# A change to a kernel

A Trainium2 kernel in Tile. Each change is traced through the code before it is run; then its result is given, and at the end why.

## The inputs

From the reference program:

~~~python
D_MODEL = 1024
BATCH = 1
SEQ = 256
DEPTH = 2
MLA_HEADS = 8
MLA_NOPE_DIM = 64
MLA_ROPE_DIM = 32
MLA_V_DIM = 64
MLA_Q_LORA = 256
MLA_KV_LORA = 128
ROPE_THETA = 10000.0
FOX_HEADS = 8
FOX_HEAD_DIM = 64
Q_BLOCK = 128
D_FF = 3584
N_EXPERTS = 8
TOP_K = 2
RMS_EPS = 1e-6
MLA_WIDTH = MLA_HEADS * MLA_V_DIM
FOX_WIDTH = FOX_HEADS * FOX_HEAD_DIM
MLA_QK_DIM = MLA_NOPE_DIM + MLA_ROPE_DIM
IN_WIDTHS = (MLA_Q_LORA, MLA_KV_LORA, MLA_ROPE_DIM, FOX_WIDTH, FOX_WIDTH, FOX_WIDTH, FOX_HEADS, D_MODEL, D_MODEL)
IN_COLS = sum(IN_WIDTHS)
N_DENSE = (DEPTH + 1) // 2
N_MOE = DEPTH // 2
kernel_name = "hybrid_mla_fox_gated_moe_adaln"
_drawn_inputs = setup_inputs
def setup_inputs(seed: int = 0) -> dict:
    key = jax.random.key(seed)
    ks = iter(jax.random.split(key, 40))
    def nrm(shape, scale):
        return jax.random.normal(next(ks), shape, jnp.float32) * scale
    def gain(shape):
        return 1.0 + nrm(shape, 0.02)
    x = nrm((BATCH, SEQ, D_MODEL), 1.0)
    c = nrm((BATCH, D_MODEL), 1.0)
    offsets = jax.random.randint(next(ks), (BATCH, 1), 0, 2048, dtype=jnp.int32)
    positions = offsets + jnp.arange(SEQ, dtype=jnp.int32)[None, :]
    return {
        "x": x,
        "c": c,
        "positions": positions,
        "ada_w": nrm((DEPTH, 2, D_MODEL, 3 * D_MODEL), 0.5 * D_MODEL ** -0.5),
        "ada_b": nrm((DEPTH, 2, 3 * D_MODEL), 0.02),
        "norm_mix_g": gain((DEPTH, D_MODEL)),
        "norm_ffn_g": gain((DEPTH, D_MODEL)),
        "w_in": nrm((DEPTH, D_MODEL, IN_COLS), D_MODEL ** -0.5),
        "b_forget": jax.random.uniform(next(ks), (DEPTH, FOX_HEADS), jnp.float32, 1.0, 4.0),
        "q_norm_g": gain((DEPTH, MLA_Q_LORA)),
        "w_uq": nrm((DEPTH, MLA_Q_LORA, MLA_HEADS * MLA_QK_DIM), MLA_Q_LORA ** -0.5),
        "kv_norm_g": gain((DEPTH, MLA_KV_LORA)),
        "w_ukv": nrm((DEPTH, MLA_KV_LORA, MLA_HEADS * (MLA_NOPE_DIM + MLA_V_DIM)), MLA_KV_LORA ** -0.5),
        "w_branch_mla": nrm((DEPTH, MLA_WIDTH, D_MODEL), MLA_WIDTH ** -0.5),
        "w_branch_fox": nrm((DEPTH, FOX_WIDTH, D_MODEL), FOX_WIDTH ** -0.5),
        "w_out": nrm((DEPTH, D_MODEL, D_MODEL), D_MODEL ** -0.5),
        "dense_w_gate": nrm((N_DENSE, D_MODEL, D_FF), D_MODEL ** -0.5),
        "dense_w_up": nrm((N_DENSE, D_MODEL, D_FF), D_MODEL ** -0.5),
        "dense_w_down": nrm((N_DENSE, D_FF, D_MODEL), D_FF ** -0.5),
        "moe_w_router": nrm((N_MOE, D_MODEL, N_EXPERTS), D_MODEL ** -0.5),
        "moe_w_gate": nrm((N_MOE, N_EXPERTS, D_MODEL, D_FF), D_MODEL ** -0.5),
        "moe_w_up": nrm((N_MOE, N_EXPERTS, D_MODEL, D_FF), D_MODEL ** -0.5),
        "moe_w_down": nrm((N_MOE, N_EXPERTS, D_FF, D_MODEL), D_FF ** -0.5),
        "final_norm_g": gain((D_MODEL,)),
    }
def setup_inputs(seed=0):
    import zlib
    import numpy as np
    out = dict(_drawn_inputs(seed))
    spreads = {}
    factors = {'norm_mix_g': 8.0,
     'norm_ffn_g': 3.563,
     'q_norm_g': 8.0,
     'kv_norm_g': 8.0,
     'final_norm_g': 2.908}
    for name, (base, spread) in spreads.items():
        noise = np.random.default_rng([zlib.crc32(name.encode()), seed]).standard_normal(out[name].shape)
        drawn = base * np.exp(spread * noise) if base else spread * noise
        out[name] = __import__('jax').numpy.asarray(drawn.astype(out[name].dtype))
    for name, factor in factors.items():
        out[name] = (out[name] * factor).astype(out[name].dtype)
    return out
~~~

## The kernel

This version passes the check below. Parts that the changes do not touch are left out, as marked.

~~~python
from contextlib import ExitStack, contextmanager
import concourse.bass as bass
import concourse.tile as tile
from concourse import mybir
from concourse._compat import with_exitstack
F32 = mybir.dt.float32
F32R = mybir.dt.float32r
BF16 = mybir.dt.bfloat16
I32 = mybir.dt.int32
AF = mybir.ActivationFunctionType
OP = mybir.AluOpType
AX = mybir.AxisListType
P = 128
D = 1024
KT = D // P
# ... lines 16 to 21 left out
NE = 8
# ... lines 23 to 63 left out
):
# ... lines 65 to 67 left out
    wp = ctx.enter_context(tc.tile_pool(name="wp", bufs=1))
    sm = ctx.enter_context(tc.tile_pool(name="sm", bufs=2))
    ps = ctx.enter_context(tc.tile_pool(name="ps", bufs=1, space=PSUM))
    dr = ctx.enter_context(tc.tile_pool(name="dr", bufs=1, space=bass.MemoryType.DRAM))
    def pA():
        return ps.tile([P, 512], F32, tag="A", name="pA", bufs=4)
    def pB():
        return ps.tile([P, 512], F32, tag="B", name="pB", bufs=4)
# ... lines 76 to 95 left out
    class Stream:
        def __init__(self):
# ... lines 98 to 104 left out
            self.slots = [(wp, "raw", RAW_BUFS)] * RAW_BUFS
# ... lines 106 to 117 left out
        def dma(self, once=None):
# ... lines 119 to 122 left out
            ch["once"] = once is not None
            pool, tag, bufs = once or self.slots[self.turn % len(self.slots)]
            self.turn += once is None
            t = pool.tile([P, 2048], F32, tag=tag, name="raw", bufs=bufs)
# ... lines 127 to 137 left out
        def widen(self, pool, n, once):
            self.dma((once, "once", 1))
            k = self.turn % len(self.slots)
            more = [(pool, "rawx", n)] * n + [(wp, t, HL_BUFS) for t in ("hi", "lo") for _ in range(HL_BUFS)]
            self.slots = more + self.slots[k:] + self.slots[:k]
            self.turn = 0
            for _ in more:
                self.dma()
        def raw(self):
            self.nr += 1
            return self.raws[self.nr - 1]["tile"]
        def refill(self, n):
            for ch in self.raws[self.nr - n:self.nr]:
                if not ch["once"]:
                    self.dma()
        def step(self, after=None):
            with ExitStack() as order:
                for ins in self.gates if after is None else after:
                    order.enter_context(tc.issue_after(ins))
                rest = self.step_()
            if after is not None:
# ... lines 159 to 163 left out
        def step_(self):
            ch, it, last = self.items[self.ni]
            self.ni += 1
            raw = ch["tile"]
            if isinstance(it, Work):
                it.fn(raw)
            else:
                hi = wp.tile([P, 2048], F32R, tag="hi", name="hi", bufs=HL_BUFS)
                lo = wp.tile([P, 2048], F32R, tag="lo", name="lo", bufs=HL_BUFS)
                if it.zero is not None:
                    nc.gpsimd.memset(it.zero(hi).bitcast(F32), 0.0)
                    nc.gpsimd.memset(it.zero(lo).bitcast(F32), 0.0)
                for dst, src in it.parts:
                    act(dst(hi), src(raw), AF.Copy)
                self.out.append((hi, lo))
            def rest():
                if not isinstance(it, Work):
                    for dst, src in it.parts:
                        tt(dst(lo), src(raw), dst(hi), op=OP.subtract)
# ... lines 183 to 197 left out
        def late_pe(self):
            for h in self.held:
                h[2] = pA()
                h[3](h[2], h[0])
        def late_dve(self):
            for a, take, p, _ in self.held:
                take(p)
            self.held = []
        def pop(self):
            self.run_deferred()
            self.popped += 1
            while len(self.out) < self.popped + HL_BUFS - 1 and self.ni < len(self.items):
                self.step()
            return self.out[self.popped - 1]
    W = Stream()
    full = lambda n=2048: (lambda t: t[:, :n])
    grid = lambda n, k=KT, a=0, b=None: (
        lambda t: t[:, :k * n].rearrange("p (k f) -> p k f", f=n)[:, :, a:n if b is None else b])
    rows = lambda w: w.rearrange("(k p) f -> p k f", p=P)
    def chunk_ws(w, a, n=256):
        W.chunk([(grid(n, w.shape[0] // P), rows(w[:, a:a + n]))], [Unit([(full(w.shape[0] // P * n),) * 2])])
    def chunk_wm(w, a):
        for h in range(2):
            W.chunk([(grid(512, 4), rows(w[512 * h:512 * h + 512, a:a + 512]))], [Unit([(full(),) * 2])])
    def chunk_rows(w, r):
        for h in range(2):
            W.chunk([(grid(D, 2), rows(w[r + 256 * h:r + 256 * h + 256, :]))], [Unit([(full(),) * 2])])
    def chunk_block(e, a, w, k):
        for r in range(0, D, k * P):
            for m in (moe_w_gate, moe_w_up):
                W.chunk([(grid(2 * w, k), rows(m[0, e][r:r + k * P, a:a + 2 * w]))], [])
    def chunk_down(e, a, w, k):
        for r in range(a, a + 2 * w, 2 * P):
            W.chunk([(grid(D, 2), rows(moe_w_down[0, e][r:r + 2 * P, :]))], [])
    def chunk_in_a(l):
        chunk_ws(w_in[l], 0)
        raw_a = lambda a, b: grid(160, KT, a, b)
        raw_f = lambda t: t[:, KT * 160:KT * 168].rearrange("p (k f) -> p k f", f=8)
        dst = lambda a, b: grid(256, KT, a, b)
# ... lines 237 to 239 left out
        W.chunk([(raw_a(0, 160), rows(w_in[l][:, 256:416])), (raw_f, rows(w_in[l][:, 1952:1960]))],
                [Unit(parts, zero=dst(136, 160))])
    def chunk_lora(l):
        raw_q = lambda a, b: (lambda t: t[:, :1536].rearrange("p (k h f) -> p k h f", k=2, h=H)[:, :, :, a:b])
        dst = lambda a, b: (lambda t: t[:].rearrange("p (k h f) -> p k h f", k=2, h=H)[:, :, :, a:b])
        W.chunk([(grid(768, 2), rows(w_uq[l]))],
                [Unit([(dst(0, 96), raw_q(0, 96)), (dst(96, 112), raw_q(80, 96)), (dst(112, 128), raw_q(64, 80))])])
        W.chunk([(full(1024), w_ukv[l])],
                [Unit([(lambda t, b=b: t[:, b * 512:b * 512 + 512].rearrange("p (h f) -> p h f", f=HD),
                        grid(P, H, b * HD, b * HD + HD)) for b in range(2)])])
    def chunk_ada(l, i, j, fn):
        for h in range(2):
            W.chunk([(grid(512, 4), rows(ada_w[l, i][512 * h:512 * h + 512, j * 512:j * 512 + 512]))],
                    [Work(lambda raw, h=h: fn(raw, h))])
# ... lines 254 to 289 left out
    pt = pA()
    nc.tensor.transpose(pt[:, 0:8], cr, ident[:8, :8])
    sc = cst.tile([P, KT], F32, name="sc")
    act(sc, pt[:, 0:8], AF.Silu)
    mod = [[cst.tile([P, 24], F32, name=f"mod{l}{i}") for i in range(2)] for l in range(DEPTH)]
    gsc = [[cst.tile([P, KT], F32, name=f"gsc{l}{i}") for i in range(2)] for l in range(DEPTH)]
    gate_b = {}
    accs = {}
    def ada_acc(raw, h):
        w3 = grid(512, 4)(raw)
# ... lines 300 to 313 left out
    def ada_cols(l, i, j, a):
        p = pA()
# ... lines 316 to 325 left out
    def ada_first(l, i, j):
        def fn(raw, h):
            if h == 0:
                ada_acc(raw, h)
                return
            p = pA()
            w3 = grid(512, 4)(raw)
# ... lines 333 to 341 left out
    def ada_fn(l, i, j):
        def fn(raw, h):
            a = ada_acc(raw, h)
            if h == 1:
                W.defer(2, lambda: ada_cols(l, i, j, a))
        return fn
    def ada_bcast_fn(l, i, j):
        def fn(raw, h):
            a = ada_acc(raw, h)
# ... lines 351 to 353 left out
            if h == 1:
                W.hold(a, take, lambda p, a_: mm(p, ones, a_, start=True, stop=True))
# ... lines 356 to 402 left out
    STEPS = [(e + a, i) for e in range(0, NE, 2) for i in range(len(BLOCKS)) for a in range(2)]
# ... lines 404 to 409 left out
    W.prime()
# ... lines 411 to 419 left out
    def rope_tables(pool):
        ang = pool.tile([P, S], F32, tag="yh0", name="ang")
        kk = pool.tile([P, S], F32, tag="yl0", name="kk")
        nc.vector.tensor_copy(kk, posi)
        ts(ang, kk, invc, None, op0=OP.mult)
        ts(kk, ang, 1.0 / TWO_PI, None, op0=OP.mult)
        ts(kk, kk, MAGIC, None, op0=OP.add)
        ts(kk, kk, -MAGIC, None, op0=OP.add)
        for cc in (C1, C2, C3):
            stt(ang, kk, -cc, ang, op0=OP.mult, op1=OP.add)
        ts(ang, ang, 3.1415925, -3.1415925, op0=OP.min, op1=OP.max)
        act(kk, ang, AF.Sin, scale=0.5)
        act(trig[:, 2, :], ang, AF.Sin)
        tt(kk, kk, kk, op=OP.mult)
        ts(trig[:, 0, :], kk, -2.0, 1.0, op0=OP.mult, op1=OP.add)
# ... lines 435 to 437 left out
    xT = xp.tile([P, KT, S], F32, tag="xT", name="xT")
    for g in range(4):
        p = pA()
# ... lines 441 to 446 left out
    sqr = wp.tile([P, 2048], F32R, tag="hi", name="hi", bufs=HL_BUFS)
# ... lines 448 to 453 left out
    class Sums:
# ... lines 455 to 458 left out
        def add(self, k):
            sq = sm.tile([P, S], F32, tag="sq", name="sq", bufs=3)
            self.sq_ins = act(sq, xT[:, k, :], AF.Square).ins
            if k in self.direct:
                if k == self.direct[-1] and self.t is not None and k - 1 in self.direct:
                    self.part(self.t, False, False)
                    self.t = None
                self.part(sq, k == self.direct[0], k == self.direct[-1] and self.t is None)
            elif self.t is None:
# ... lines 468 to 478 left out
    def warm(n):
        if n:
            p = pB()
            for _ in range(n):
                mm(p[:, 0:P], ones, ones, start=True, stop=True)
    def norm_of(sums, between=None, cols=True, first=None):
        if first is None:
            with in_order(ENG.PE):
                if sums.t is not None:
# ... lines 488 to 493 left out
        if between is not None:
# ... lines 495 to 534 left out
    def modulate(l, i, pss):
        _, r = norm_of(pss, W.late_pe) if isinstance(pss, Sums) else pss
        hh = hl.tile([P, KT, S], F32R, tag="hh", name="hh")
        hL = hl.tile([P, KT, S], F32R, tag="hl", name="hL")
# ... lines 539 to 542 left out
        with in_order(ENG.DVE, ENG.Activation):
            first(0)
            for k in range(KT):
                a = act(hh[:, k, :], us[k], AF.Identity, bias=mod[l][i][:, k:k + 1])
                if k + 1 < KT:
                    first(k + 1)
                v = stt(hL[:, k, :], us[k], mod[l][i][:, k:k + 1], hh[:, k, :], op0=OP.add, op1=OP.subtract)
                if k == (GK if l + i else GK0):
                    W.gates = [a.ins, v.ins]
        W.late_dve()
# ... lines 553 to 561 left out
    def unit_ws(o, u, xh, xl, kts=KT, n=256, m0=0):
# ... lines 563 to 568 left out
    def two_ws(hh, hL):
        u = [W.pop() for _ in range(2)]
        p = [pA() for _ in range(2)]
        for k in range(KT):
            for i in range(2):
                h3, l3 = [a[:].rearrange("p (k f) -> p k f", f=256) for a in u[i]]
                for m in range(2):
                    f = slice(m * P, m * P + P)
                    ws3(p[i][:, m * S:m * S + S], h3[:, k, f], l3[:, k, f], hh[:, k, :], hL[:, k, :],
                        k == 0 and m == 0, k == KT - 1 and m == 1, skip_group_check=True)
        return p
    def mixer(l, pss, router=None):
        with tc.tile_pool(name=f"me{l}", bufs=1, reuse_waits="tile") as me, \
# ... lines 582 to 609 left out
            def f_proj(dst, half, scale):
                p = pA()
                unit_ws(p, W.pop(), hh, hL)
# ... lines 613 to 639 left out
            uq = W.pop()
            qh = uq[0][:].rearrange("p (k h f) -> p k h f", k=2, h=H)
            ql = uq[1][:].rearrange("p (k h f) -> p k h f", k=2, h=H)
            for h2 in range(4):
                p = pA()
# ... lines 645 to 652 left out
            ukv = W.pop()
            for g in range(2):
                p = pA()
# ... lines 656 to 664 left out
            for t in range(NT):
                p = pA()
# ... lines 667 to 679 left out
            def att_s(j):
                b, g = divmod(j, H // 2)
                ps_ = [pB() for _ in range(2)]
# ... lines 683 to 721 left out
            def att_v(j):
                b, g = divmod(j, H // 2)
                v = (vm, vf)[b]
                p = pA()
                two = [(64 * a, slice(128 * g + 64 * a, 128 * g + 64 * a + 64), st.pop(2 * j + a)) for a in range(2)]
                for o, f, pt_ in two:
                    mm(p[o:o + 64, 0:S], v[:, 0, f], pt_[:, 0:S], start=True, stop=False)
                for o, f, pt_ in two:
# ... lines 730 to 732 left out
            def filler():
                pv = [pA() for _ in range(NT)]
                for half in range(2):
                    u = W.pop()
                    for t in range(NT):
                        for k in range(4):
                            kk2 = 4 * half + k
                            wm3(pv[t], u[0][:, k * 512:k * 512 + 512], u[1][:, k * 512:k * 512 + 512],
                                hh[:, kk2, t * P:t * P + P], hL[:, kk2, t * P:t * P + P], kk2 == 0, kk2 == KT - 1)
# ... lines 742 to 745 left out
                for g in range(8):
                    p = pA()
                    unit_ws(p, W.pop(), hh, hL)
                    if g % 4 == 0:
                        sg[g // 4] = mx.tile([P, KT, S], F32, tag=("qT", "kT")[g // 4], name="sg")
# ... lines 751 to 762 left out
            for _ in fill:
# ... lines 764 to 766 left out
            mh = hl.tile([P, KT, S], F32R, tag="hh", name="mh")
            ml = hl.tile([P, KT, S], F32R, tag="hl", name="ml")
            for half in range(2):
                pp = []
                for b in range(2):
                    u = W.pop()
                    for g in range(2):
                        p = pA()
# ... lines 775 to 786 left out
            for g in range(4):
                p = pA()
                unit_ws(p, W.pop(), mh, ml)
                for a in range(2):
# ... lines 791 to 794 left out
                    if router is not None and m < 6:
                        router(m)
            return pss
    def dense(pss):
        with tc.tile_pool(name="ff", bufs=2, reuse_waits="tile") as fp:
            hh, hL = modulate(0, 1, pss)
            yp = [pB() for _ in range(4)]
            def down(prev, u, first, last):
                ah, al = prev
                h3 = u[0][:].rearrange("p (a f) -> p a f", f=D)
                l3 = u[1][:].rearrange("p (a f) -> p a f", f=D)
                for a in range(2):
                    for m in range(KT):
# ... lines 808 to 813 left out
            for i in range(14):
                if i == 0:
                    pg, pu = two_ws(hh, hL)
                else:
                    pg, pu = pA(), pA()
                    unit_ws(pg, W.pop(), hh, hL)
                sl = fp.tile([P, 512], F32, tag="sl", name="sl")
                act(sl, pg, AF.Silu)
                if i > 0:
                    unit_ws(pu, W.pop(), hh, hL)
                tt(sl, sl, pu, op=OP.mult)
                ah = fp.tile([P, 2, S], F32R, tag="ah", name="ah", bufs=4)
                al = fp.tile([P, 2, S], F32R, tag="al", name="al", bufs=4)
                sl3 = sl[:].rearrange("p (a s) -> p a s", a=2)
                act(ah, sl3, AF.Copy)
                tt(al, sl3, ah, op=OP.subtract)
                q.append((ah, al))
                if (i >= 2 and i % 2 == 0) or i == 13:
                    for _ in range(2):
                        down(q.pop(0), W.pop(), nd == 0, nd == 13)
                        nd += 1
            pss2 = Sums((1, 3, 5, 7))
            for m in range(KT):
                stt(xT[:, m, :], yp[m // 2][:, (m % 2) * S:(m % 2) * S + S], mod[0][1][:, 16 + m:17 + m], xT[:, m, :],
                    op0=OP.mult, op1=OP.add)
                pss2.add(m)
            return pss2
    def moe(l, pss):
        with tc.tile_pool(name="mo", bufs=1, reuse_waits="tile") as mo, \
                tc.tile_pool(name="mv", bufs=2, reuse_waits="tile") as mv, \
                tc.tile_pool(name="rx", bufs=1, reuse_waits="tile") as rx, ExitStack() as late:
            once = tc.tile_pool(name="once", bufs=1, reuse_waits="tile")
            W.widen(rx, RAWX_BUFS, once.__enter__())
            mt = None
            h1 = mo.tile([P, NT, D], F32R, tag="h1", name="h1")
            h2 = mo.tile([P, NT, D], F32R, tag="h2", name="h2")
            XG = {}
            OHM = {}
            def onehot(e):
                oh = mv.tile([P, NT, 2 * P], F32R, tag="oh", name="oh", bufs=1)
                for t in range(NT):
                    for a in range(2):
                        ts(oh[:, t, a * P:a * P + P], slot, rank[:, t, e + a:e + a + 1], None, op0=OP.is_equal)
                OHM[e] = oh
            def modulated(p, xg, k, n):
                g_, s_ = gsc[l][1][:, k:k + 1], mod[l][1][:, k:k + 1]
                if k in MD:
                    ts(xg[:, k, 0:n], p, g_, s_, op0=OP.mult, op1=OP.add)
                else:
                    act(xg[:, k, 0:n], p, AF.Identity, scale=g_, bias=s_)
            def gather(e, ks=range(KT), bank=pB):
                oh = OHM[e]
                if e not in XG:
                    XG[e] = mv.tile([P, KT, 2 * P], F32, tag="xg", name="xg", bufs=1)
                for k in ks:
                    p = bank()
                    n = 0
                    for hp in (h1, h2):
                        for t in range(NT):
                            mm(p[:, 0:S], hp[:, t, k * P:k * P + P], oh[:, t, :], start=(n == 0), stop=(n == 3))
                            n += 1
                    modulated(p[:, 0:S], XG[e], k, S)
            cPE, cAD = {}, {}
            def count(e):
                load = lambda *engines: nc.values_load(cnt[0:1, e:e + 1], engines=list(engines), min_val=0, max_val=S)
                cPE[e] = load(ENG.PE)
                cAD[e] = load(ENG.Activation, ENG.DVE)
            def more(cs, e, fn):
                with tc.If(cs[e] > S0):
                    with in_order(ENG.PE):
                        fn(0)
                        with tc.If(cs[e] > S0 + SG):
                            with in_order(ENG.PE):
                                fn(1)
            def unit(st, ahead=()):
                e, w, nk, (G, U) = st["e"], st["w"], st["nk"], st["p"][:2]
                xg, o = XG[e - e % 2], (e % 2) * P
                two = [W.raw() for _ in range(2)]
                for kk in range(nk):
                    k = st["k"]
                    for raw, bank in zip(two, (G, U)):
                        for c in range(2):
                            w0 = (2 * kk + c) * w
                            mm(bank[64 * c:64 * c + 64, 0:w], xg[:, k, o:o + S0], raw[:, w0:w0 + w],
                               start=k == 0, stop=k == KT - 1)
                    st["raw"].append((k, kk, two))
# ... lines 900 to 917 stand in the diff
                                q = 64 * (m ^ g) + 32 * c
# ... lines 919 to 925 stand in the diff
                e, w, p = st["e"], st["w"], st["p"]
                sl = sm.tile([P, 512], F32, tag="acc", name="sl")
                act(sl[:, 0:w], p[0][:, 0:w], AF.Silu)
                tt(sl[:, 0:w], sl[:, 0:w], p[1][:, 0:w], op=OP.mult)
                st["sl"] = sl
            def gated_more(st):
                e, w, p = st["e"], st["w"], st["p"]
                sg = sm.tile([P, 512], F32, tag="acc", name="sg")
                def fn(g):
                    a, b = slice(64 * g, 64 * g + 64), slice(64 - 64 * g, 128 - 64 * g)
                    act(sg[b, 0:w], p[2 + g][a, 0:w], AF.Silu)
                    tt(am[e % 2][a, 0:w], sg[b, 0:w], p[2 + g][b, 0:w], op=OP.mult)
                more(cAD, e, fn)
            def trans(st):
                n = st["w"] // P
                p = pA()
                for k in range(n):
                    nc.tensor.transpose(p[:, k * P:k * P + P], st["sl"][:, k * P:k * P + P], ident)
                at = mt.tile([P, 512], F32, tag="at", name="at")[:].rearrange("p (a s) -> p a s", s=P)
                nc.scalar.copy(at[:, 0:n, :], p[:, 0:n * P].rearrange("p (a s) -> p a s", s=P))
                st["at"] = at
            def turn_more(st):
                for k in range(st["w"] // P):
                    nc.tensor.transpose(st["pm"][:, k * P:k * P + P], am[st["e"] % 2][:, k * P:k * P + P], ident)
            def copy_more(st):
                n = st["w"] // P
                with tc.If(cAD[st["e"]] > S0):
                    nc.scalar.copy(atm[:, 0:n, :], st["pm"][:, 0:n * P].rearrange("p (a s) -> p a s", s=P))
            Y = {}
            def down(st, first, last, ahead=()):
                e, n, at = st["e"], st["w"] // P, st["at"]
                if first:
                    Y[e] = [pB() for _ in range(2)]
                y, ym = Y[e]
                todo = []
                for h in range(n):
                    raw = W.raw()
                    for i in range(2):
                        c, f = divmod(2 * h + i, n)
                        a, z = first and h == i == 0, last and h == n - 1 and i == 1
                        for d in range(2):
                            mm(y[64 * d:64 * d + 64, :], at[:, f, 64 * c:64 * c + 64],
                               raw[:, i * D + 512 * d:i * D + 512 * d + 512], start=a, stop=z)
                        todo.append((raw, i, c, f, a, z))
                    if h < len(ahead):
                        ahead[h]()
                def fn(g):
                    for raw, i, c, f, a, z in todo:
                        for d in range(4):
                            mm(ym[32 * d:32 * d + 32, S * g:S * g + S],
                               atm[:, f, 64 * g + 32 * c:64 * g + 32 * c + 32],
                               raw[:, i * D + S * d:i * D + S * d + S], start=a and g == 0, stop=z,
                               skip_group_check=True)
                more(cPE, e, fn)
                W.refill(n)
            xp_ = {}
            def split1(t, g):
                act(h1[:, t, g * 512:g * 512 + 512], xp_[t, g], AF.Copy, scale=rc[:, t:t + 1])
            def split2(t, g):
                o = slice(g * 512, g * 512 + 512)
                stt(h2[:, t, o], xp_[t, g], rc[:, t:t + 1], h1[:, t, o], op0=OP.mult, op1=OP.subtract)
            def between():
                for k in (6, 7):
                    router(k)
                lgs = sm.tile([P, S], F32, tag="u", name="lgs", bufs=2)
                nc.scalar.copy(lgs[0:8], pl[0:8, 0:S])
                for t in range(NT):
                    for g in range(2):
                        p = pA()
                        for k in range(4):
                            nc.tensor.transpose(p[:, k * P:k * P + P], xT[:, 4 * g + k, t * P:t * P + P], ident)
                        xp_[t, g] = p
                    nc.tensor.transpose(pt[:, 8 * t:8 * t + 8], lgs[0:8, t * P:t * P + P], ident[:8, :8])
            pl = rl[0]
            pt = pl[:, S:S + 24]
            L = mo.tile([P, NT, NE], F32, tag="L", name="L")
            with in_order(ENG.PE, ENG.Activation, ENG.DVE):
                rc, pm = norm_of(pss, between, cols=False)
                for t in range(NT):
                    stt(L[:, t, :], pt[:, 8 * t:8 * t + 8], rc[:, t:t + 1], tb, op0=OP.mult, op1=OP.add)
                order = [(t, g) for g in range(2) for t in range(NT)]
                for o in order:
                    split1(*o)
                x2 = xp.tile([P, NT, D], F32, tag="xT", name="x2")
                def keep(t, g):
                    nc.scalar.copy(x2[:, t, g * 512:g * 512 + 512], xp_[t, g])
                finish, weigh = routing(mo, L, pm)
                split2(0, 0)
                keep(0, 0)
                finish()
                onehot(0)
                for o in order[1:]:
                    split2(*o)
                keep(*order[1])
                gather(0, range(4))
                st = block(0, BLOCKS[0])
                unit(st, [lambda k=k: gather(0, (k,)) for k in range(4, KT)])
                for o in order[2:]:
                    keep(*o)
            am = [mv.tile([P, 512], F32, tag="am", name="am") for _ in range(2)]
            for a in am:
                nc.gpsimd.memset(a, 0.0)
            yv = mv.tile([P, D], F32, tag="yv", name="yv", bufs=1)
            nc.gpsimd.memset(yv[S0:P, :], 0.0)
            OHT = {}
            def onehot_t(e, dt=F32R):
                oh = OHM[e - e % 2]
                a = e % 2
                p = pA()
                for t in range(NT):
                    mm(p[:, t * P:t * P + P], oh[:, t, a * P:a * P + P], idr, start=True, stop=True)
                o = mt.tile([P, S], dt, tag="oht", name="oht")
                nc.scalar.copy(o, p[:, 0:S])
                OHT[e] = o
            def scatter(e, o, g, *vs):
                f = slice(g * 512, g * 512 + 512)
                for t in range(NT):
                    p = pA()
                    for n, v in enumerate(vs):
                        mm(p, o[:, t * P:t * P + P], v, start=n == 0, stop=n == len(vs) - 1)
                    stt(x2[:, t, f], p, comb[:, t, e:e + 1], x2[:, t, f], op0=OP.mult, op1=OP.add)
            def rows_of(e):
                y, ym = Y.pop(e)
                for d in range(2):
                    a, f = slice(64 * d, 64 * d + 64), slice(512 * d, 512 * d + 512)
                    tt(yv[0:S0, f], y[a, :], gate_b["g"][a, f], op=OP.mult)
                def fn(g):
                    for d in range(4):
                        a, f = slice(32 * d, 32 * d + 32), slice(S * d, S * d + S)
                        tt(yv[S0 + SG * g:S0 + SG * g + SG, f], ym[a, S * g:S * g + S], gate_b["g"][a, f], op=OP.mult)
                more(cAD, e, fn)
            def rows_split(g):
                f = slice(g * 512, g * 512 + 512)
                yh = mv.tile([P, 512], F32R, tag="yh", name="yh", bufs=1)
                yl = mv.tile([P, 512], F32R, tag="yl", name="yl", bufs=1)
                nc.scalar.copy(yh, yv[:, f])
# ... lines 1062 to 1068 stand in the diff
            done = []
            with in_order(ENG.PE):
                count(0)
                for n, (e, i) in enumerate(STEPS):
# ... lines 1073 to 1078 stand in the diff
                    if n == 1:
                        trans(done[0])
                    rows = n - 1 if n > 2 and STEPS[n - 1][1] == 0 else None
                    if rows is not None:
                        er = STEPS[n - 1][0] - 2
                        scatter(er, OHT[er], 0, *vs)
                        vs = rows_split(1)
# ... lines 1086 to 1101 stand in the diff
                        mt = late.enter_context(tc.tile_pool(name="mt", bufs=2, reuse_waits="tile"))
                        atm = mt.tile([P, 4, P], F32, tag="atm", name="atm", bufs=1)
                    if n == 1:
                        weigh()
                    ahead = []
                    if i == len(BLOCKS) - 1 and e % 2 == 1 and e + 1 < NE:
                        onehot(e + 1)
                        ahead = [lambda k=k: gather(e + 1, (k, k + 1), pA) for k in range(0, KT, 2)]
                    if prev is not None:
                        down(prev, i == 1, i == 0, ahead)
                    if i == 2:
                        onehot_t(e, F32R if e + 1 < NE else F32)
                    if n > 0:
                        trans(st)
                    if rows is not None:
                        scatter(er, OHT.pop(er), 1, *vs)
                    done.append(st)
                    if i == 0 and n > 1:
                        rows_of(e - 2)
                        vs = rows_split(0)
# ... lines 1122 to 1127 stand in the diff
                    for g in range(2):
                        vs = rows_split(g) if e < NE - 1 else (yv[:, g * 512:g * 512 + 512],)
                        scatter(e, OHT[e], g, *vs)
            overflow(mo, mv, mt, h1, h2, modulated, scatter, yv)
            fs = mo.tile([P, NT, 4], F32, tag="fs", name="fs")
            junk = [mt.tile([P, 512], F32, tag="at", name="junk") for _ in range(2)]
            h = [slice(g * 512, g * 512 + 512) for g in range(2)]
            with in_order(ENG.DVE, ENG.Activation):
                act(fs[:, 0, 3:4], x2[:, 0, 0:1], AF.Sqrt, scale=0.0, bias=ones[:, 0:1])
                act(junk[0], x2[:, 0, h[0]], AF.Square, accum_out=fs[:, 0, 0:1])
                for t, g in ((1, 0), (1, 1), (0, 1)):
                    stt(junk[1], x2[:, t, h[g]], 1.0, x2[:, t, h[g]], op0=OP.mult, op1=OP.mult,
                        accum_out=fs[:, t, g:g + 1])
                tt(fs[:, :, 2], fs[:, :, 0], fs[:, :, 1], op=OP.add)
                act(fs[:, :, 2], fs[:, :, 2], AF.Sqrt, bias=epsc, scale=1.0 / D)
                tt(x2[:, 1, h[0]], x2[:, 1, h[0]], gfin[:, h[0]], op=OP.mult)
                nc.vector.reciprocal(fs[:, :, 3], fs[:, :, 2])
                stt(x2[:, 0, h[0]], x2[:, 0, h[0]], fs[:, 0, 3:4], gfin[:, h[0]], op0=OP.mult, op1=OP.mult)
                nc.sync.dma_start(out[0, 0:P, h[0]], x2[:, 0, h[0]])
                act(x2[:, 1, h[0]], x2[:, 1, h[0]], AF.Copy, scale=fs[:, 1, 3:4])
                nc.scalar.dma_start(out[0, P:2 * P, h[0]], x2[:, 1, h[0]])
                for t in range(NT):
                    stt(x2[:, t, h[1]], x2[:, t, h[1]], fs[:, t, 3:4], gfin[:, h[1]], op0=OP.mult, op1=OP.mult)
                    nc.sync.dma_start(out[0, t * P:t * P + P, h[1]], x2[:, t, h[1]])
    rank = cst.tile([P, NT, NE], F32, name="rank")
    comb = cst.tile([P, NT, NE], F32, name="comb")
    ovf = cst.tile([1, 1], I32, name="ovf")
    cnt = cst.tile([1, NE], I32, name="cnt")
    slot = cst.tile([P, P], F32, name="slot")
    nc.gpsimd.iota(slot, pattern=[[1, P]], base=0, channel_multiplier=0, allow_small_or_imprecise_dtypes=True)
    before = cst.tile([P, NT, NE, NE], F32, name="before")
    nc.gpsimd.iota(before, pattern=[[0, NT], [-1, NE], [1, NE]], base=0, channel_multiplier=0,
                   allow_small_or_imprecise_dtypes=True)
    ts(before, before, 0.0, 1.0, op0=OP.is_ge, op1=OP.add)
    idr = cst.tile([P, P], F32R, name="idr")
    nc.scalar.activation(idr, ident, AF.Copy)
    tri = cst.tile([P, P], BF16, name="tri")
    ts(tri, jp, 0.0, None, op0=OP.is_gt)
    onb = cst.tile([P, P], BF16, name="onb")
    nc.vector.memset(onb, 1.0)
    wr = cst.tile([P, KT, NE], F32, name="wr")
    tb = cst.tile([P, NE], F32, name="tb")
    gate_b["g"] = cst.tile([P, D], F32, name="gateb")
    gate_b["b"] = gate_b["g"]
    def routing(mo, L, p):
        tag = lambda n, w=NE, dt=F32: mo.tile([P, NT, w], dt, tag=n, name=n)
        four = lambda n: sm.tile([P, NT, NE, NE], F32, tag="sq", name=n, bufs=3)
        gt, ge = four("rgt"), four("rge")
        lo_ = L[:].rearrange("p t (o e) -> p t o e", o=1).to_broadcast([P, NT, NE, NE])
        le_ = L[:].rearrange("p t (e o) -> p t e o", o=1).to_broadcast([P, NT, NE, NE])
        tt(gt, lo_, le_, op=OP.is_gt)
        tt(ge, lo_, le_, op=OP.is_ge)
        tt(gt, gt, ge, op=OP.add)
        tt(gt, gt, before, op=OP.is_ge)
        n = tag("rn")
        nc.vector.tensor_reduce(n, gt, axis=AX.X, op=OP.add)
        msk = tag("msk", NE, BF16)
        ts(msk, n, 2.0, None, op0=OP.is_lt)
        mm(p[:, 0:8], tri, msk[:, 0, :], start=True, stop=True)
        mm(p[:, 8:16], onb, msk[:, 0, :], start=True, stop=False)
        mm(p[:, 8:16], tri, msk[:, 1, :], start=False, stop=True)
        mm(p[:, 16:24], onb, msk[:, 0, :], start=True, stop=False)
        mm(p[:, 16:24], onb, msk[:, 1, :], start=False, stop=True)
        a = tag("rd")
        most = mo.tile([P, 16], F32, tag="most", name="most")[:, 0:1]
        ts(a, msk, -1000.0, 1000.0, op0=OP.mult, op1=OP.add)
        def finish():
            tt(rank, a, p[:, 0:16].rearrange("p (t e) -> p t e", t=NT), op=OP.add)
            nc.vector.tensor_reduce(most, p[:, 16:24], axis=AX.X, op=OP.max)
            nc.vector.tensor_copy(cnt, p[0:1, 16:24])
        def weigh():
            m = tag("rm", 2)
            bc = lambda i: m[:, :, i:i + 1].to_broadcast([P, NT, NE])
            nc.vector.tensor_reduce(m[:, :, 0:1], L, axis=AX.X, op=OP.max)
            tt(comb, L, bc(0), op=OP.subtract)
            act(comb, comb, AF.Exp)
            tt(comb, comb, msk, op=OP.mult)
            nc.vector.tensor_reduce(m[:, :, 1:2], comb, axis=AX.X, op=OP.add)
            nc.vector.reciprocal(m[:, :, 1:2], m[:, :, 1:2])
            tt(comb, comb, bc(1), op=OP.mult)
            nc.vector.tensor_copy(ovf, most[0:1])
        return finish, weigh
    def overflow(mo, mv, mt, h1, h2, modulated, scatter, yv):
        most = nc.values_load(ovf[0:1, 0:1], min_val=0, max_val=S)
        with tc.If(most > P):
            with tc.For_i(0, NE, 1) as i:
# ... lines 1214 to 1216 left out
                def weights(src, k):
                    t = wp.tile([P, 2048], F32, tag="raw", name="raw", bufs=RAW_BUFS)
                    nc.sync.dma_start(t[:].rearrange("p (k f) -> p k f", k=k), rows(src))
                    return t
                oh = mv.tile([P, NT, 2 * P], F32R, tag="oh", name="oh", bufs=1)
# ... lines 1222 to 1225 left out
                xg = mv.tile([P, KT, 2 * P], F32, tag="xg", name="xg", bufs=1)
# ... lines 1227 to 1243 left out
                y = [pB() for _ in range(2)]
                for j in range(7):
                    gu = []
                    for w in (wg, wu):
                        p = pA()
                        for half in range(2):
                            u = weights(w[512 * half:512 * half + 512, j * 512:j * 512 + 512], 4)
                            for k in range(4):
                                kk2 = 4 * half + k
                                mm(p, xg[:, kk2, 0:P], u[:, k * 512:k * 512 + 512], start=kk2 == 0, stop=kk2 == KT - 1)
# ... lines 1254 to 1260 left out
                    at = mt.tile([P, 512], F32, tag="at", name="at")[:].rearrange("p (a s) -> p a s", s=P)
# ... lines 1262 to 1275 left out
                for tab in (rank, comb):
                    mvd = mo.tile([P, NT, NE], F32, tag="mvd", name="mvd")
                    nc.vector.tensor_copy(mvd[:, :, 0:NE - 1], tab[:, :, 1:NE])
                    nc.vector.tensor_copy(tab[:, :, 0:NE - 1], mvd[:, :, 0:NE - 1])
    pss = norm_of(None, first=xsum)
    for n in range(10):
        W.step()
        if n == 3:
            warm(WD)
        if n == 0:
            pt = pA()
            nc.tensor.transpose(pt[:, 0:128], prm, ident)
            nc.scalar.copy(prmc, pt[:, 0:128])
    pt = pA()
# ... lines 1290 to 1292 left out
    with tc.issue_after(W.gates[0]):
        nc.scalar.dma_start(wr, moe_w_router[0].rearrange("(k p) e -> p k e", p=P))
    with tc.issue_after(W.gates[0]):
# ... lines 1296 to 1298 left out
    def router(k):
        if k == 0:
            rl.append(pB())
            for n in range(KT):
                mm(rl[0][:, S + 16:S + 24], mod[1][1][:, n:n + 1].to_broadcast([P, P]), wr[:, n, :], start=(n == 0),
                   stop=(n == KT - 1))
# ... lines 1305 to 1307 left out
        mm(rl[0][0:8, 0:S], wr[:, k, :], u, start=(k == 0), stop=(k == KT - 1))
# ... lines 1309 to 1336 left out
~~~

## The check

Each version is built for the chip and then run in the instruction-level simulator with its race detector on. The run must end, and the outputs must be finite and agree with the reference within bounds. A version can fail by a data race, a semaphore race, a deadlock, NaN or inf, wrong values, a read of memory that it has not written, or a refusal by the build. The simulator fills memory that was never written with NaN and refuses most reads of bytes that still belong to an earlier tile. Tile gives a tile its slot at its first write; tiles of one tag take their slots in the order in which the code first writes them, while other ready work may be reordered; a deadlock over slots is found when the kernel is built.

## Change 1, to the kernel above

~~~diff
--- before.py
+++ after.py
@@ -900,18 +900,20 @@
                     st["k"] += 1
                     if kk < len(ahead):
                         ahead[kk]()
-            def units(st):
-                while st["k"] < KT:
+            def units(st, to=KT):
+                while st["k"] < to:
                     unit(st)
             def units_more(st, old=None):
                 e, w = st["e"], st["w"]
                 xg, o = XG[e - e % 2], (e % 2) * P + S0
-                st["p"] += [pA() for _ in range(2)]
+                if len(st["p"]) == 2:
+                    st["p"] += [pA() for _ in range(2)]
+                todo, st["raw"] = st["raw"], []
                 def fn(g):
                     if g == 0 and old is not None:
                         turn_more(old)
                     H_ = st["p"][2 + g]
-                    for k, kk, two in st["raw"]:
+                    for k, kk, two in todo:
                         for m, raw in enumerate(two):
                             for c in range(2):
                                 w0 = (2 * kk + c) * w
@@ -919,7 +921,7 @@
                                 mm(H_[q:q + 32, 0:w], xg[:, k, o + SG * g:o + SG * g + SG], raw[:, w0:w0 + w],
                                    start=k == 0, stop=k == KT - 1)
                 more(cPE, e, fn)
-                W.refill(2 * KT // st["nk"])
+                W.refill(2 * len(todo) // st["nk"])
             def block(e, blk):
                 return {"e": e, "w": blk[1], "nk": blk[2], "k": 0, "p": [pA() for _ in range(2)], "raw": []}
             def gated_units(st):
@@ -1062,7 +1064,6 @@
                 tt(yl, yv[:, f], yh, op=OP.subtract)
                 return yh, yl
             def last_down(st):
-                st["pm"] = pA()
                 with tc.If(cPE[st["e"]] > S0):
                     turn_more(st)
                 copy_more(st)
@@ -1073,6 +1074,14 @@
                     prev = done[n - 2] if n >= 2 else None
                     if n > 0:
                         st = block(e, BLOCKS[i])
+                    old = prev if prev is not None and prev["e"] == e else None
+                    if prev is not None:
+                        prev["pm"] = pA()
+                    if i > 0:
+                        units(st, KT // 2)
+                        units_more(st, old)
+                        if old is not None:
+                            copy_more(prev)
                     units(st)
                     if n == 0:
                         count(1)
@@ -1086,16 +1095,10 @@
                     if i == 1 and e % 2 == 1 and e + 1 < NE:
                         count(e + 1)
                         count(e + 2)
-                    old = prev if prev is not None and prev["e"] == e else None
-                    if prev is not None:
-                        if old is None:
-                            last_down(prev)
-                        else:
-                            prev["pm"] = pA()
-                    units_more(st, old)
+                    if prev is not None and old is None:
+                        last_down(prev)
+                    units_more(st)
                     gated_units(st)
-                    if old is not None:
-                        copy_more(prev)
                     gated_more(st)
                     if n == 0:
                         once.__exit__(None, None, None)
@@ -1122,6 +1125,7 @@
                 gfin = rx.tile([P, 2048], F32, tag="rawx", name="gfin", bufs=RAWX_BUFS)[:, 0:D]
                 nc.scalar.dma_start(gfin, bcast_rows(final_norm_g, 1))
                 for e in (NE - 2, NE - 1):
+                    done[e - NE]["pm"] = pA()
                     last_down(done[e - NE])
                     down(done[e - NE], False, True)
                     rows_of(e)
~~~

### Trace

1. The hunks in order.
 - `units(st, to=KT)`: the loop bound on `st["k"]` becomes a parameter; touches banks G, U (tag "A").
 - `units_more`: two more `pA()` tiles (H0, H1) only on the first call; `st["raw"]` is taken into `todo` and emptied.
 - `W.refill(2 * len(todo) // st["nk"])`: refills only the raws of this call; tags "raw", "rawx", "hi", "lo".
 - `last_down`: loses `st["pm"] = pA()`.
 - Step loop, top: `old` is computed early, `prev["pm"] = pA()` is called early; for `i > 0` the order becomes `units(st, KT // 2)`, `units_more(st, old)`, `copy_more(prev)`, then the rest.
 - Step loop, lower: `last_down(prev)` stays for `old is None`; `units_more(st)` runs the remaining half; `copy_more` is gone from after `gated_units`.
 - Tail: `done[e - NE]["pm"] = pA()` before `last_down`.

2. `units` and the refill count. Are the halves whole units? `chunk_block` loads `grid(2 * w, k)` into a 2048-wide tile, so w = 512 allows nk = 2 and w = 256 allows nk = 4. The values of `BLOCKS` are left out, but either divides KT // 2 = 4. For nk = 2, four k values make two `unit` calls and four raws; `2 * 4 // 2 = 4` matches. For nk = 4, one call and two raws; `2 * 4 // 4 = 2` matches. With i = 0, `todo` holds 8 entries and the count is `2 * 8 // nk`, the old value. `refill` takes `self.raws[self.nr - n:self.nr]`, and no `W.raw()` falls between a half and its refill on the i > 0 path: `copy_more` reads none. The count closes.

3. Does splitting the accumulation spoil G, U, H0 or H1? G and U get `start=k == 0` in the first half and `stop=k == KT - 1` in the second. H0 and H1 likewise, with `todo` carrying k = 0..3 and then k = 4..7. The Trainium skill's PSUM page says `first_mm` clears bits over the whole bank in the quadrants written, so an intervening group matters only in the same bank. `pA()` tiles are [P, 512] F32, a whole 2 KiB bank each, so live tiles never share one. Both conditional halves test the same register `cPE[e]` against the same limits, so neither half runs without the other. Values close.

4. Names and first writers. At n = 2, `STEPS[2]` is (0, 1) and `prev = done[0]`, also expert 0, so `old` is `done[0]`. Its `am[0]` was written by `gated_more` at n = 0 (or by the memset), before `turn_more(old)`. `copy_more(prev)` now writes `atm` earlier; `trans(done[0])` at n = 1 already needs `mt`, and `atm` is allocated on the line after it, so the name exists by n = 2. `down(prev, ...)` still follows. `am` is rewritten by the later `gated_more(st)`, after `turn_more`. The operands are unchanged in kind: transposes from SBUF into PSUM, a scalar copy back. These close.

5. Slots of tag "A", old order, at n = 2. `pA` declares `bufs=4`. `units(st)` finishes G and U. Then the conditional block on PE writes pm (`turn_more(old)`), H0, and in the nested `If`, H1: five tiles in all. Does the fifth find a slot? G and U are complete before the block. `gated_units(st)`, `act(sl[:, 0:w], p[0][:, 0:w], AF.Silu)` and the `tt` with `p[1]`, depends only on those matmuls and is on Activation and DVE, which `in_order(ENG.PE)` does not bind here. It can therefore be scheduled before the block and release G and U. Three slots are then enough for pm, H0 and H1, with four present. The old order has a way through.

6. The same count in the new order, at n = 2.
 - `units(st, KT // 2)` writes G and U for k = 0..3: two slots. Their last matmuls, k = 7, stand in the later `units(st)`, and `gated_units` reads them only after that. Neither can be released yet.
 - `units_more(st, old)`: `fn(0)` runs `turn_more(old)`, the first write of pm: slot three. Then H0 = `st["p"][2]` is written: slot four.
 - `fn(1)` in the nested `If` writes H1 = `st["p"][3]`: a fifth slot is required.
 Moving the `pA()` calls changes nothing, since a slot is taken at the first write.

7. Can any of the four be freed before H1 is written?
 - G, U: they need matmuls from the second `units(st)`, which stand after this block on PE, and `with in_order(ENG.PE):` around the step loop keeps them there.
 - H0: it needs the second `units_more(st)` and then `gated_more(st)`, both later still.
 - pm: its only reader is `copy_more(prev)`, in the program after the block. It reads what `turn_more` wrote inside the block, so it cannot go before the block.
 Only pm leaves a question.

8. Could `copy_more` run while PE is inside the block? On the chip, Activation has its own queue and could copy pm while PE waits in the nested `If`. Under Tile, however, an `If` is scheduled as one discrete unit, and its inside is not interleaved with instructions outside. `copy_more` is itself a separate `with tc.If(cAD[st["e"]] > S0)`. The release of pm thus comes only after the block closes, while the block cannot close until H1 has a slot. The cycle is H1 → release of pm → `copy_more` → end of the block → H1. The runtime count does not matter, because slots are assigned when the kernel is built, whether or not the nested branch would be taken.

9. Is n = 2 special? Every step with i > 0 has `prev` from the same expert, so the same five tiles meet at n = 2, 3 and so on. Steps with i = 0 do not: there `last_down(prev)` writes and copies pm before `units_more(st)`, and G and U are complete, so `gated_units` can free them. In the tail, pm is allocated just before `last_down`, as formerly inside it. Those places close.

10. Other "A" tiles at this point, such as the one in `trans`, have readers earlier in program order (`nc.scalar.copy(at...)`) and only add to the demand until released. They cannot supply a fifth slot.

11. Weighing. Raw accounting, accumulation flags, `am` and `atm` close. The certain fault is the PSUM demand at n = 2: G, U, pm, H0 and H1 are live together over four slots of tag "A", because the split holds G and U open across the conditional block that formerly came after their completion. The residual doubt is whether the builder can release pm from inside the open block. The forecast is a slot deadlock found at the build.

Verdict before the run: it deadlocks (chance of passing: 10 in 100).

### Result

The version deadlocked.

~~~text
DeadlockException: Deadlock detected!
Tile oh_9064 (needed by I-9065, InstTensorScalarPtr from kernel.py::856) is waiting for a slot of tag 'oh' (without tag= or offset=, a tile's tag is its name) of pool 'mv' (bufs=1); all of that tag's slots are held by oh_7423.
Tile pA_7795 (needed by I-7814, BassTileConditionalBlock from kernel.py::882) is waiting for a slot of tag 'A' of pool 'ps' (bufs=4); only 2 of that tag's slots are held (by pA_7793, pA_7794), but this control-flow block can't start until as many are free as its body uses.
Tile raw_7850 (needed by I-7851, InstDMACopy from kernel.py::129) is waiting for a slot of tag 'rawx' of pool 'rx' (bufs=7); all of that tag's slots are held by raw_7309, raw_7311, raw_7313, raw_7315, raw_7763, raw_7765, raw_7767.
Tile raw_7910 (needed by I-7911, InstDMACopy from kernel.py::129) is waiting for a slot of tag 'hi' of pool 'wp' (bufs=3); all of that tag's slots are held by raw_7317, raw_7319, raw_7321.
Tile raw_7916 (needed by I-7917, InstDMACopy from kernel.py::129) is waiting for a slot of tag 'lo' of pool 'wp' (bufs=3); all of that tag's slots are held by raw_7323, raw_7325, raw_7327.
Tile raw_8040 (needed by I-8041, InstDMACopy from kernel.py::129) is waiting for a slot of tag 'raw' (without tag= or offset=, a tile's tag is its name) of pool 'wp' (bufs=4); all of that tag's slots are held by raw_7633, raw_7635, raw_7637, raw_7639.
If the tiles on a line above must be live at the same time, raise bufs= for their tag or give some of them another tag.
  line 1336, in kernel: with _tile.TileContext(nc) as tc:
~~~

## Trying a fix

Steps 6 to 8 found this fault: at n = 2 pA_7793 and pA_7794 are G and U, and the conditional block from line 882 needs three more of tag 'A' (pm from pA_7795, H0, H1), with two left. Moving `turn_more(old)` to the second half cuts its demand to two.

~~~diff
--- before.py
+++ after.py
@@ -1080,7 +1080,5 @@
                     if i > 0:
                         units(st, KT // 2)
-                        units_more(st, old)
-                        if old is not None:
-                            copy_more(prev)
+                        units_more(st)
                     units(st)
                     if n == 0:
@@ -1098,6 +1096,8 @@
                     if prev is not None and old is None:
                         last_down(prev)
-                    units_more(st)
+                    units_more(st, old)
                     gated_units(st)
+                    if old is not None:
+                        copy_more(prev)
                     gated_more(st)
                     if n == 0:
~~~

The first block takes H0 and H1 beside G and U: four of four. After the second `units(st)`, `gated_units` can free G and U, so the second block finds a slot for pm. The new risk is `trans(done[0])` at n = 1 and `scatter` at i = 1, which now also need that release first; the 'acc' tag has a slot for it. Left-out lines keep some doubt. Chance of passing: 80 in 100.

The patched version passed the check.

The run confirms that the patched version builds and passes; it was not run on a chip. It cures the fault, and the first half and its earlier refill stay. It gives up the early `turn_more(old)` and `copy_more(prev)`. With `i > 0`, any tag 'A' tile first written between the two blocks, as in the first `scatter` at i = 1, now waits for `gated_units`. The try was wrong to count `trans(done[0])` at n = 1 as a risk: `STEPS[1]` is (1, 0), so `if i > 0` does not apply there and no split holds G and U open. Neither edit was tested alone.

## Why change 1 failed

The message gives the deciding rule: a control-flow block "can't start until as many are free as its body uses". The nested `If` counts whether or not its branch would run, because slots are given when the kernel is built.

Before the change, `units(st)` finished both banks first, so `gated_units` could free them ahead of the block: four free for three. The waits on the other tags are likely work stalled behind it.

On a chip. The build stops while the instructions are being ordered, so no program exists and nothing reaches a chip.

The trace in hindsight. Step 6 decided it: five tiles for four slots, with two banks held open by the split. The count is right, the mechanism partly not.

In step 6, "the first write of pm: slot three" and "H0 = `st["p"][2]` is written: slot four" are false: only two slots are held, because the block waits for all its slots before it starts. Step 8, "the block cannot close until H1 has a slot", is false likewise: it cannot start. The cycle through `copy_more` is therefore not the one met; the block waits for G and U, whose last matmuls stand behind it on PE.

This makes the doubt left in step 11 beside the point: no release of pm from inside an open block comes into it. The patched version still has pm in a block with H0 and H1, but in the second one, where those two already hold their slots and G and U can be freed.

To carry over. For each tag, add the tiles that stay open across a control-flow block to the slots that tiles first written in its body use, nested `If` included, and compare with the tag's `bufs`: the block needs those slots free before it starts. A matmul group split around the block keeps its tile open across it. Tiles whose last use stands behind the block, as with pm, H0 and H1 here, each need a slot of their own.
